# A change to a kernel

A Trainium2 kernel in raw Bass. Each change is traced through the code before it is run; then its result is given, and at the end why.

## The inputs

From the reference program:

~~~python
D_MODEL = 1024
BATCH = 1
SEQ = 512
DEPTH = 1
GRID_W = 64
NA_HEADS = 8
NA_HEAD_DIM = 64
NA_WIDTH = NA_HEADS * NA_HEAD_DIM
WIN_H_MAX = 8
WIN_W = 16
GLA_HEADS = 4
GLA_DK = 64
GLA_DV = 128
GLA_KEY_WIDTH = GLA_HEADS * GLA_DK
GLA_VAL_WIDTH = GLA_HEADS * GLA_DV
GLA_GATE_RANK = 16
GLA_GATE_NORMALIZER = 16.0
GLA_CHUNK = 64
MIX_WIDTH = NA_WIDTH + GLA_VAL_WIDTH
IN_SIZES = (NA_WIDTH, NA_WIDTH, NA_WIDTH, GLA_KEY_WIDTH, GLA_KEY_WIDTH, GLA_VAL_WIDTH, GLA_VAL_WIDTH, GLA_GATE_RANK, GLA_GATE_RANK)
IN_PROJ_WIDTH = sum(IN_SIZES)
N_GROUPS = 4
EXPERTS_PER_GROUP = 8
N_EXPERTS = N_GROUPS * EXPERTS_PER_GROUP
TOP_K_IN_GROUP = 2
D_FF_EXPERT = 512
RMS_EPS = 1e-6
kernel_name = 'hybrid_na_gla_hiermoe_encoder'
_drawn_inputs = setup_inputs
def setup_inputs(seed: int = 0) -> dict:
    key = jax.random.key(seed)
    ks = jax.random.split(key, 20)
    nrm = lambda k, shape, scale: jax.random.normal(k, shape, jnp.float32) * scale
    L = DEPTH
    return {
        'x': nrm(ks[0], (BATCH, SEQ, D_MODEL), 1.0),
        'norm_mix_g': 1.0 + nrm(ks[1], (L, D_MODEL), 0.01),
        'w_in': nrm(ks[2], (L, D_MODEL, IN_PROJ_WIDTH), D_MODEL ** -0.5),
        'w_g2_f': nrm(ks[3], (L, GLA_GATE_RANK, GLA_KEY_WIDTH), GLA_GATE_RANK ** -0.5),
        'b_g_f': nrm(ks[4], (L, GLA_KEY_WIDTH), 0.1),
        'w_g2_b': nrm(ks[5], (L, GLA_GATE_RANK, GLA_KEY_WIDTH), GLA_GATE_RANK ** -0.5),
        'b_g_b': nrm(ks[6], (L, GLA_KEY_WIDTH), 0.1),
        'gla_norm_g': 1.0 + nrm(ks[7], (L, GLA_DV), 0.01),
        'rpb': nrm(ks[8], (L, NA_HEADS, 2 * WIN_H_MAX - 1, 2 * WIN_W - 1), 0.02),
        'w_out': nrm(ks[9], (L, MIX_WIDTH, D_MODEL), MIX_WIDTH ** -0.5),
        'norm_ffn_g': 1.0 + nrm(ks[10], (L, D_MODEL), 0.01),
        'w_grp': nrm(ks[11], (L, D_MODEL, N_GROUPS), D_MODEL ** -0.5),
        'b_grp': nrm(ks[12], (L, N_GROUPS), 0.01),
        'w_exp': nrm(ks[13], (L, D_MODEL, N_EXPERTS), D_MODEL ** -0.5),
        'b_exp': nrm(ks[14], (L, N_EXPERTS), 0.01),
        'w_gate': nrm(ks[15], (L, N_EXPERTS, D_MODEL, D_FF_EXPERT), D_MODEL ** -0.5),
        'w_up': nrm(ks[16], (L, N_EXPERTS, D_MODEL, D_FF_EXPERT), D_MODEL ** -0.5),
        'w_down': nrm(ks[17], (L, N_EXPERTS, D_FF_EXPERT, D_MODEL), D_FF_EXPERT ** -0.5),
        'final_norm_g': 1.0 + nrm(ks[18], (D_MODEL,), 0.01),
    }
def setup_inputs(seed=0):
    import zlib
    import numpy as np
    out = dict(_drawn_inputs(seed))
    spreads = {}
    factors = {'norm_mix_g': 2.865,
     'b_g_f': 2.755,
     'gla_norm_g': 6.659,
     'rpb': 8.0,
     'norm_ffn_g': 3.817,
     'b_grp': 5.223,
     'b_exp': 5.499,
     'final_norm_g': 5.814}
    for name, (base, spread) in spreads.items():
        noise = np.random.default_rng([zlib.crc32(name.encode()), seed]).standard_normal(out[name].shape)
        drawn = base * np.exp(spread * noise) if base else spread * noise
        out[name] = __import__('jax').numpy.asarray(drawn.astype(out[name].dtype))
    for name, factor in factors.items():
        out[name] = (out[name] * factor).astype(out[name].dtype)
    return out
~~~

## The kernel

This version passes the check below. Parts that the changes do not touch are left out, as marked.

~~~python
from contextlib import ExitStack
import concourse.bass as bass
from concourse import mybir
ALU = mybir.AluOpType
ACT = mybir.ActivationFunctionType
AX = mybir.AxisListType
F32 = mybir.dt.float32
BF16 = mybir.dt.bfloat16
U32 = mybir.dt.uint32
I32 = mybir.dt.int32
P = 128
D = 1024
T = 512
TT = T // P
KC = D // P
# ... lines 16 to 18 left out
NA_HEADS, NA_DIM = 8, 64
# ... lines 20 to 23 left out
NKEY = KEY_W * ROWS
# ... lines 25 to 35 left out
EXPERTS = GROUPS * PER_GROUP
FF = 512
FC = FF // P
SLOTS = 64
RING = 3
UNITS = 11
SETS = 4
LAST = EXPERTS - 1
PIECES = 4
HALVED = range(25, LAST)
EPS = 1e-6
# ... lines 47 to 49 left out
UNIT_BANKS = 2
GV_UNITS = range(1, 5)
# ... lines 52 to 60 stand in the diff
def landed(e, of_halved, of_3):
    return sum(of_halved if n in HALVED else of_3 if n == 3 else 16 for n in range(e % SETS, e + 1, SETS))
def ff_chunk(k):
    return slice(256 * (k // 2) + k % 2, 256 * (k // 2) + 256, 2)
def words(kib):
    return int(kib * 256)
def mixer_and_moe(nc, x, x_T, rpb, w_in, w_g2, b_g, gla_g, g_mix, w_out, g_ffn_T, w_r, b_r, w_gate, w_up, w_down, g_fin,
                  c_small, c_mask, c_scan, c_tok, out, limit=8):
    with ExitStack() as ctx:
        arena = ctx.enter_context(nc.sbuf_tensor("arena", [P, words(219)], F32))
        pbank = [ctx.enter_context(nc.psum_tensor(f"bank{i}", [P, 512], F32)) for i in range(8)]
# ... lines 72 to 74 left out
        y_tok = nc.dram_tensor("y_tok", [2 * T * 2, D // 2], F32).ap()
        def sem(name):
            return ctx.enter_context(nc.semaphore(name))
        def at(kib, *shape):
            n = 1
            for s in shape:
                n *= s
            v = arena[:, words(kib):words(kib) + n]
            if len(shape) == 2:
                return v.rearrange("p (a b) -> p a b", b=shape[1])
            if len(shape) == 3:
                return v.rearrange("p (a b c) -> p a b c", b=shape[1], c=shape[2])
            return v
        hT = at(0, KC, T)
        w_buf = [at(16, KC, 512), at(32, KC, 512)]
        bias = at(48, NA_HEADS, 3, NKEY)
# ... lines 91 to 128 left out
        junk2 = at(209, D // 2)
# ... lines 130 to 134 left out
        gfb = at(128, D)
# ... lines 136 to 138 left out
        def take(n):
            v = small[:, pos[0]:pos[0] + n]
            pos[0] += n
            return v
        ident, upper, causal, iota, iota1 = take(128), take(128), take(64), take(SLOTS), take(SLOTS)
        gmix, bg = take(8), take(4)
        b_r_sb = take(LG)
        gffn = take(KC)
        ssq, root, rstd = take(TT), take(TT), take(TT)
        dec = take(4 * NCH).rearrange("p (m n) -> p m n", m=4)
        oss, oroot, orstd = (take(16).rearrange("p (t h) -> p t h", t=TT) for _ in range(3))
        nmax, psum_, rsum = (take(32).rearrange("p (u h) -> p u h", h=2) for _ in range(3))
        ssq2 = take(2 * TT).rearrange("p (t h) -> p t h", h=2)
        root2, rstd2 = take(TT), take(TT)
# ... lines 153 to 158 stand in the diff
        def rtake(*shape):
            n = 1
# ... lines 161 to 179 left out
        hidT = at(205, 2, 2, SLOTS)
        hid = [at(206 + i, 256) for i in range(RING)]
        y_sb = [at(209 + 2 * i, 512) for i in range(RING)]
        pick = [at(215 + 0.5 * i, TT * SLOTS // 2).bitcast(BF16).rearrange("p (t s) -> p t s", t=TT)
                for i in range(RING)]
# ... lines 185 to 191 left out
        def gate_and_up(e, k, cols):
            gate = gate_unit(e)[:, k, cols]
            step = words(unit_kib[(3 * e + 1) % UNITS] - unit_kib[3 * e % UNITS])
            return bass.AP(gate.tensor, gate.offset, [gate.ap[0], [step, 2], gate.ap[-1]])
        def down_unit(e):
# ... lines 197 to 206 stand in the diff
        row_lo, row_hi = tok_c[:, 0:TT].unsqueeze(2), tok_c[:, TT:2 * TT].unsqueeze(2)
        row_odd, half_col = tok_c[:, 2 * TT:2 * TT + 1], tok_c[:, 2 * TT + 1:]
        later = extra[:, 80:84].unsqueeze(2)
        sooner = extra[:, 84:88].unsqueeze(2)
        page = extra[:, 88:96].rearrange("p (t k) -> p t k", k=2)
        by_slot = [at(207 + 0.5 * k, TT * SLOTS // 2).bitcast(BF16).rearrange("p (t s) -> p t s", t=TT) for k in range(2)]
        by_expert = [at(208 + 1.25 * k, TT * 5 * EXPERTS // 2).bitcast(BF16).rearrange("p (t a e) -> p t a e", t=TT, a=5)
                     for k in range(2)]
# ... lines 215 to 220 stand in the diff
        g_sil = at(132, FF)
        g_hid = at(134, FF)
        g_hidT = at(136, FC, P)
        g_cw = at(138, TT, EXPERTS)
        g_col = at(139, TT, 1)
# ... lines 226 to 231 left out
        sumsq_done, ms_done, root_done, rstd_done = sem("sumsq_done"), sem("ms_done"), sem("root_done"), sem("rstd_done")
# ... lines 233 to 247 left out
        s_done, s_added, nmax_done = sem("s_done"), sem("s_added"), sem("nmax_done")
        exp_done, rsum_done, p_scaled = sem("exp_done"), sem("rsum_done"), sem("p_scaled")
# ... lines 250 to 256 stand in the diff
        route_step, cdiff_done, cexp_done = sem("route_step"), sem("cdiff_done"), sem("cexp_done")
        first_picked, picked = sem("first_picked"), sem("picked")
# ... lines 259 to 262 left out
        last_gu_in, last_d_in = [sem(f"last_gu_in{i}") for i in range(PIECES)], [sem(f"last_d_in{i}") for i in range(2)]
        y_stored = [sem(f"y_stored{i}") for i in range(RING)]
        xt_done, xt_evicted, gu_done, sil_done = sem("xt_done"), sem("xt_evicted"), sem("gu_done"), sem("sil_done")
        hid_done, ht_done, ht_evicted, d_done, y_evicted = (sem("hid_done"), sem("ht_done"), sem("ht_evicted"),
                                                            sem("d_done"), sem("y_evicted"))
# ... lines 268 to 274 stand in the diff
            sem("a_T"), sem("a_copied"), sem("a_w"), sem("a_gu"), sem("a_sil"), sem("a_hid"), sem("a_d"), sem("a_acc"),
            sem("a_cw"))
        x_d = x.rearrange("b (t p) d -> (b t) p d", p=P)
        out_d = out.rearrange("b (t p) d -> (b t) p d", p=P)
# ... lines 279 to 286 left out
        halves = [slice(0, KC // 2), slice(KC // 2, KC)]
        all_k = slice(0, KC)
# ... lines 289 to 292 left out
        def _(sp):
# ... lines 294 to 350 left out
            def load_over_residual(t):
# ... lines 352 to 354 left out
                sp.wait_ge(sumsq_done, TT + 2 * (t + 1))
# ... lines 356 to 381 left out
            sp.wait_ge(d_done, LAST - 3)
            for part in range(PIECES):
                ks = slice(part * KC // PIECES, (part + 1) * KC // PIECES)
                sp.dma_start(gate_unit(LAST)[:, ks], wg_d[LAST][:, ks]).then_inc(last_gu_in[part], 16)
                sp.dma_start(up_unit(LAST)[:, ks], wu_d[LAST][:, ks]).then_inc(last_gu_in[part], 16)
            sp.wait_ge(gu_done, LAST - 2)
            for h in range(2):
                sp.dma_start(down_unit(LAST)[:, 2 * h:2 * h + 2].rearrange("p c d -> p (c d)"),
                             wd_d[LAST][:, h]).then_inc(last_d_in[h], 16)
            sp.wait_ge(d_done, EXPERTS - 2)
            sp.dma_start(gfb, g_fin.broadcast_to((P, D))).then_inc(gf_in, 16)
            for i in range(RING):
                sp.wait_ge(y_stored[i], 16 * len(range(i, LAST, RING)))
            for t in range(TT):
                for k in (1, 0):
                    sp.dma_start(got[k][:, t], y_tok_d[k, t]).then_inc(pages_in[t], 16)
            sp.wait_ge(most_done, 1)
            general = sp.value_load(most[0:1, 0:1], min_val=0, max_val=T)
            with sp.If(general > limit):
                sp.wait_ge(d_done, EXPERTS)
                with sp.Fori(0, EXPERTS) as e:
                    sp.wait_ge(a_acc, TT * 2 * e + 1)
# ... lines 404 to 416 stand in the diff
        @block.tensor
        def _(pe):
# ... lines 419 to 689 left out
            def pick_rows(e, t0, t1):
# ... lines 691 to 694 left out
                for t in range(t0, t1):
                    if e == 0:
                        pe.wait_ge(parts_done, 2 * (t + 1))
                    for k in range(KC):
                        for i in range(3):
                            mm = pe.matmul(pbank[3][:, k * SLOTS:(k + 1) * SLOTS], h2_part[t][i][:, k], pick[e % RING][:, t],
# ... lines 701 to 703 left out
            def last_hot_T():
                pe.wait_ge(picked, EXPERTS)
                for t in range(TT):
                    mm = pe.transpose(pbank[3][:, t * P:(t + 1) * P], last_hot[:, t], ident)
                mm.then_inc(xt_done, 1)
            def residual_rows(t, half):
                for i in range(3):
# ... lines 711 to 716 stand in the diff
                    if e not in HALVED:
                        pe.wait_ge(wu_in[e % SETS], landed(e, 32, 32))
# ... lines 719 to 733 stand in the diff
                            pe.matmul(both[:, 0], xT[:, k], gate_unit(e)[:, k, cols], start=(k == 0), stop=False)
                            mm = pe.matmul(both[:, 1], xT[:, k], up_unit(e)[:, k, cols], start=False, stop=(k == KC - 1))
# ... lines 736 to 738 left out
            def hidden_T(e):
                pe.wait_ge(hid_done, e + 1)
                pe.nop(nofuse=True)
                for cc in range(2):
                    mm = pe.transpose(pbank[4][:, cc * P:(cc + 1) * P], hid[e % RING][:, cc:256:2], ident)
                mm.then_inc(ht_done, 1)
            def down(e):
                pe.wait_ge(ht_evicted, e + 1)
                if e < LAST:
                    pe.wait_ge(wd_in[e % SETS], landed(e, 16, 32))
                for kc in range(FC):
# ... lines 750 to 756 stand in the diff
            def destinations():
                pe.wait_ge(rows_split, 1)
# ... lines 759 to 780 left out
            def later_rows(t):
                pe.wait_ge(pages_in[t], 32)
                for half in range(2):
                    pe.matmul(pbank[SHARE_BANK[2 * t + half]][:], later_diag[:, t], got[1][:, t, half * 512:(half + 1) * 512],
                              start=False, stop=False)
            def last_rows(t):
                for half in range(2):
                    rows = slice(64 * half, 64 * half + 64)
                    pe.matmul(pbank[SHARE_BANK[2 * t + half]][:], last_pick[rows, t], y_sb[LAST % RING][rows],
                              start=False, stop=True).then_inc(share_done, 1)
            for e in range(EXPERTS):
                gate_up(e)
                if e == 0:
# ... lines 794 to 821 stand in the diff
                for t in range(TT):
                    for g in range(2):
                        if 2 * t + g >= 1:
                            pe.wait_ge(a_copied, 2 * t + g)
                        for k in range(4):
                            for i in range(3):
                                mm = pe.matmul(pbank[0][:, k * P:(k + 1) * P], h2_part[t][i][:, 4 * g + k], ident_b,
# ... lines 829 to 831 left out
                with pe.Fori(0, EXPERTS) as e:
                    pe.wait_ge(a_w, 48 * e + 48)
                    for t in range(TT):
                        c = TT * e + t
                        for g in range(2):
                            for k in range(KC):
                                mm = pe.matmul(pbank[1 + g][:], g_hT[t][:, k], (up_unit(LAST) if g else gate_unit(LAST))[:, k],
# ... lines 839 to 842 left out
                        for k in range(FC):
                            mm = pe.transpose(pbank[3][:, k * P:(k + 1) * P], g_hid[:, ff_chunk(k)], ident)
# ... lines 845 to 853 left out
        def _(act):
            def scaled_copy(dst, src, scale):
                return nc.scalar.activation(dst, src, ACT.Identity, scale=scale)
            for t in range(TT):
                act.wait_ge(x_in_sb[t], 16)
                nc.scalar.activation(junk[:, t], x1[:, t], ACT.Square, accum_out=ssq[:, t:t + 1]).then_inc(sumsq_done, 1)
                act.wait_ge(ms_done, t + 1)
                nc.scalar.activation(root[:, t:t + 1], ssq[:, t:t + 1], ACT.Sqrt).then_inc(root_done, 1)
# ... lines 862 to 866 left out
            for m in range(4):
                act.wait_ge(gates_done, m + 1)
                nc.scalar.activation(gz[:, m], pbank[6 + m % 2][:], ACT.Identity, bias=bg[:, m:m + 1]).then_inc(z_done, 1)
# ... lines 870 to 872 left out
            nc.scalar.activation(gE, gd, ACT.Exp, scale=-1.0).then_inc(soft_step, 1)
            act.wait_ge(soft_step, 2)
            nc.scalar.activation(gd, gE, ACT.Ln, bias=1.0).then_inc(soft_step, 1)
            act.wait_ge(rstd_done, TT)
# ... lines 877 to 883 left out
            nc.scalar.activation(gE, gd, ACT.Exp, scale=1.0 / 16).then_inc(decay_exps, 1)
            nc.scalar.activation(gz, gd, ACT.Exp, scale=-1.0 / 16).then_inc(decay_exps, 1)
            act.wait_ge(d3_done, 2)
            act.wait_ge(q_rel_done, 1)
            nc.scalar.activation(gE, gd, ACT.Exp, scale=1.0 / 16).then_inc(decay_exps, 1)
            gbn = gb.rearrange("p m (n i) -> p m n i", i=CHUNK)
            nc.scalar.activation(dec[:, 0:2], gbn[:, 0:2, :, CHUNK - 1], ACT.Exp, scale=1.0 / 16).then_inc(decay_exps, 1)
            nc.scalar.activation(dec[:, 2:4], gbn[:, 2:4, :, 0], ACT.Exp, scale=1.0 / 16).then_inc(decay_exps, 1)
            gla_q_evict(3)
            act.wait_ge(k_rel_done, 1)
            nc.scalar.activation(gz, gb, ACT.Exp, scale=1.0 / 16).then_inc(decay_exps, 1)
            act.wait_ge(bias_done, 3 * NA_HEADS)
            for t in range(TT):
                act.wait_ge(unit_done, 10 + t)
                nc.scalar.copy(rg[:, t], pbank[(9 + t) % 2][:])
                nc.scalar.activation(r_exp[:, t], pbank[(9 + t) % 2][:], ACT.Exp, scale=-1.0).then_inc(unit_evicted, 1)
# ... lines 900 to 911 left out
            for m in range(4):
                act.wait_ge(unit_done, 14 + m)
                nc.scalar.activation(na_q[:, m].rearrange("p (w r) -> p w r", r=ROWS),
                                     pbank[(13 + m) % 2][:].rearrange("p (r w) -> p w r", w=GRID_W),
                                     ACT.Identity, scale=NA_DIM ** -0.5).then_inc(unit_evicted, 1)
# ... lines 917 to 931 left out
            nc.scalar.activation(oroot, oss, ACT.Sqrt).then_inc(oroot_done, 1)
# ... lines 933 to 965 left out
            def square(t, half):
                act.wait_ge(x1_done, 2 * t + half + 1)
                act.wait_ge(sumsq_done, TT + 2 * t + half)
                nc.scalar.activation(junk2, x1[:, t, half * 512:(half + 1) * 512], ACT.Square, scale=D ** -0.5,
                                     accum_out=ssq2[:, t, half:half + 1]).then_inc(sumsq_done, 1)
            def square_root(t):
                act.wait_ge(ms_done, TT + t + 1)
                nc.scalar.activation(root2[:, t:t + 1], ssq2[:, t, 0:1], ACT.Sqrt).then_inc(root_done, 1)
# ... lines 974 to 1020 left out
            nc.scalar.activation(oroot[:, 0, 0:1], oss[:, 0, 0:1], ACT.Silu)
            def silu(e):
# ... lines 1023 to 1038 stand in the diff
            general = act.value_load(most[0:1, 0:1], min_val=0, max_val=T)
            with act.If(general > limit):
# ... lines 1041 to 1046 left out
                with act.Fori(0, EXPERTS) as e:
                    for t in range(TT):
                        c = TT * e + t
                        act.wait_ge(a_gu, c + 1)
                        nc.scalar.activation(g_sil, pbank[1][:], ACT.Silu, scale=rstd2[:, t:t + 1]).then_inc(a_sil, 1)
                        act.wait_ge(a_T, c + 2 * TT + 1)
                        nc.scalar.copy(g_hidT.rearrange("p a b -> p (a b)"), pbank[3][:]).then_inc(a_copied, 1)
# ... lines 1054 to 1070 stand in the diff
                    nc.vector.tensor_scalar(gx[:, k], x_raw[:, k], gmix[:, k:k + 1], None, ALU.mult).then_inc(gx_done, 1)
            dve.wait_ge(lr_in, 32)
            for t in range(TT):
                dve.wait_ge(sumsq_done, t + 1)
                nc.vector.tensor_scalar(ssq[:, t:t + 1], ssq[:, t:t + 1], 1.0 / D, EPS, ALU.mult, ALU.add).then_inc(ms_done, 1)
                dve.wait_ge(root_done, t + 1)
                nc.vector.reciprocal(rstd[:, t:t + 1], root[:, t:t + 1]).then_inc(rstd_done, 1)
                dve.wait_ge(rstd_done, t + 1)
                nc.vector.tensor_scalar(rstd_diag[:, t], ident, rstd[:, t:t + 1], None, ALU.mult).then_inc(diag_done, 1)
# ... lines 1080 to 1083 left out
            tt(lr, pbank[0][:], rstd_row, ALU.mult).then_inc(unit_evicted, 1)
# ... lines 1085 to 1090 left out
            for m in range(4):
                src, dst = (gz[:, m], gb[:, m]) if m < 2 else (gz[:, m, ::-1], gb[:, m, ::-1])
                nc.vector.tensor_tensor_scan(dst, scan_keep, src, 0.0, ALU.mult, ALU.add).then_inc(scan_done, 1)
# ... lines 1094 to 1109 left out
            tt(per_dir(q_rel), per_dir(gE), same_dirs(gq), ALU.mult).then_inc(q_rel_done, 1)
# ... lines 1111 to 1115 left out
            tt(per_dir(q_exp), per_dir(gz), same_dirs(gq), ALU.mult).then_inc(q_exp_done, 1)
            for t in range(TT):
                dve.wait_ge(unit_evicted, 10 + t)
                nc.vector.tensor_scalar(r_exp[:, t], r_exp[:, t], 1.0, None, ALU.add).then_inc(r_step, 1)
# ... lines 1120 to 1122 left out
                tt(rg[:, t], rg[:, t], r_exp[:, t], ALU.mult).then_inc(r_step, 1)
# ... lines 1124 to 1126 left out
                tt(rv, rv, gain, ALU.mult).then_inc(rg_done, 1)
# ... lines 1128 to 1135 left out
            for s in range(NCH - 1):
# ... lines 1137 to 1139 left out
                for d in range(2):
                    n, nxt = (s, s + 1) if d == 0 else (NCH - 1 - s, NCH - 2 - s)
                    for hp in range(HP):
# ... lines 1143 to 1146 left out
                        else:
                            nc.vector.scalar_tensor_tensor(s_prev[:, m, nxt], s_prev[:, m, n], dec[:, m, n:n + 1], new,
                                                           ALU.mult, ALU.add).then_inc(state_used, 1)
            dve.wait_ge(oss_done, 16)
            nc.vector.tensor_scalar(oss, oss, 1.0 / DV, EPS, ALU.mult, ALU.add).then_inc(o_norm_step, 1)
# ... lines 1152 to 1173 left out
            tt(wr_sb, wr_sb, gffn.unsqueeze(2).broadcast_to((P, KC, LG)), ALU.mult).then_inc(router_ready, 1)
            dve.wait_ge(bias_done, 3 * NA_HEADS)
            def scale_probs(u):
# ... lines 1177 to 1179 left out
                tt(probs[u % 4], probs[u % 4], rsum[:, u].unsqueeze(2).broadcast_to((P, 2, NKEY)), ALU.mult).then_inc(p_scaled, 1)
            for i in range(NU + 5):
# ... lines 1182 to 1186 left out
                if i % 2 == 0 and i >= 6:
# ... lines 1188 to 1190 left out
                    tt(xv, xv, pbank[GLA_BANK[j]][:], ALU.add).then_inc(og_added, 1)
                if i < NU:
# ... lines 1193 to 1196 left out
                    for par in range(2):
                        tt(probs[i % 4][:, par], pbank[2 + 2 * (i % 2) + par][:, 0:NKEY], bias[:, 2 * pair + par, BIAS_VAR[b]],
                           ALU.add).then_inc(s_added, 1)
# ... lines 1200 to 1208 left out
            def route_groups(t0, t1):
                dve.wait_ge(lg_done, t1)
                for t in range(t0, t1):
                    nc.vector.scalar_tensor_tensor(lg[:, t], pbank[6 + t % 2][:, 0:LG], rstd2[:, t:t + 1], b_r_sb, ALU.mult,
                                                   ALU.add).then_inc(lg_evicted, 1)
# ... lines 1214 to 1220 left out
            def route_experts(t0, t1):
# ... lines 1222 to 1240 left out
                tt(both_b[:, ts], hot[0][:, ts], hot[1][:, ts], ALU.add).then_inc(both_done, n)
# ... lines 1242 to 1249 left out
            def split_rstd():
                tt(gexp, lg[:, :, 0:GROUPS], gtop[:, :, 0:1].broadcast_to((P, TT, GROUPS)), ALU.subtract).then_inc(cdiff_done, 1)
                tt(ediff, etop[:, :, 1:2], etop[:, :, 0:1], ALU.subtract).then_inc(cdiff_done, 1)
# ... lines 1253 to 1259 left out
            def residual(t, half):
                dve.wait_ge(wo_done, 2 * t + half + 1)
                xv = x1[:, t, half * 512:(half + 1) * 512]
                tt(xv, xv, pbank[2 * (t % 2) + half][:], ALU.add).then_inc(x1_done, 1)
            def mean_square(t):
                dve.wait_ge(sumsq_done, TT + 2 * (t + 1))
                nc.vector.scalar_tensor_tensor(ssq2[:, t, 0:1], ssq2[:, t, 0:1], EPS, ssq2[:, t, 1:2], ALU.add,
                                               ALU.add).then_inc(ms_done, 1)
            def inverse_root(t):
                dve.wait_ge(root_done, TT + t + 1)
                nc.vector.reciprocal(rstd2[:, t:t + 1], root2[:, t:t + 1]).then_inc(rstd_done, 1)
# ... lines 1271 to 1322 left out
            def slots_and_weights():
# ... lines 1324 to 1332 left out
                tt(later, eid[:, :, 0:1], eid[:, :, 1:2], ALU.is_gt)
                then(tt(sooner, eid[:, :, 0:1], eid[:, :, 1:2], ALU.is_lt))
                nc.vector.scalar_tensor_tensor(page[:, :, 0:1], later, float(2 * T // 256), row_lo, ALU.mult, ALU.add)
                then(nc.vector.scalar_tensor_tensor(page[:, :, 1:2], later, float(-2 * T // 256), row_hi, ALU.mult, ALU.add))
                for k in range(2):
                    m = tt(by_expert[k][:, :, 0], hot[k], page[:, :, k:k + 1].broadcast_to((P, TT, EXPERTS)), ALU.mult)
# ... lines 1339 to 1341 left out
            def weights():
                dve.wait_ge(cexp_done, 1)
                then(nc.vector.tensor_reduce(gsum, gexp, AX.X, ALU.add))
                dve.wait_ge(cexp_done, 2)
                then(nc.vector.tensor_scalar(eden, eexp, 1.0, None, ALU.add))
                then(tt(eden, eden, gsum, ALU.mult))
                then(nc.vector.reciprocal(comb[:, :, 0:1], eden))
                then(tt(comb[:, :, 1:2], comb[:, :, 0:1], eexp, ALU.mult))
                tt(part, comb, later.broadcast_to((P, TT, 2)), ALU.mult)
                then(tt(comb_by, comb, sooner.broadcast_to((P, TT, 2)), ALU.mult))
                tt(comb_by[:, :, 0:1], comb_by[:, :, 0:1], part[:, :, 1:2], ALU.add)
                then(tt(comb_by[:, :, 1:2], comb_by[:, :, 1:2], part[:, :, 0:1], ALU.add))
            def rows_T_evict(e):
                dve.wait_ge(xt_done, e + 1)
                tt(xT, pbank[3][:].rearrange("p (k t) -> p k t", k=KC), gffn.unsqueeze(2).broadcast_to((P, KC, SLOTS)),
# ... lines 1357 to 1375 stand in the diff
                                                       ALU.is_equal, ALU.mult)
# ... lines 1377 to 1382 stand in the diff
                nc.vector.tensor_reduce(rstd_slot, pbank[7][:, 2 * EXPERTS:5 * EXPERTS].rearrange("p (i e) -> p e i", i=3), AX.X,
                                        ALU.add).then_inc(rows_joined, 1)
                nc.vector.scalar_tensor_tensor(tab_f, pbank[7][:, 0:EXPERTS], 256.0, half_col.broadcast_to((P, EXPERTS)),
                                               ALU.mult, ALU.add).then_inc(rows_joined, 1)
                dve.wait_ge(rows_joined, 2)
                tt(tab_f, tab_f, pbank[7][:, EXPERTS:2 * EXPERTS], ALU.add).then_inc(rows_joined, 1)
# ... lines 1389 to 1391 left out
            for e in range(EXPERTS):
                if 1 <= e < LAST:
# ... lines 1394 to 1397 left out
                if e < LAST:
                    rows_T_evict(e + 1)
# ... lines 1400 to 1414 stand in the diff
            with dve.If(general > limit):
                dve.wait_ge(d_done, EXPERTS)
                for t in range(TT):
                    x2_by_chunk = x2[:, t].rearrange("p (k q) -> p k q", k=KC)
                    nc.vector.tensor_scalar(g_cw[:, t], hot[0][:, t], comb[:, t, 0:1], None, ALU.mult).then_inc(a_cw, 1)
                    tt(x2_by_chunk, h2_part[t][0], h2_part[t][1], ALU.add).then_inc(a_cw, 1)
                    dve.wait_ge(a_cw, 4 * t + 2)
                    nc.vector.scalar_tensor_tensor(g_cw[:, t], hot[1][:, t], comb[:, t, 1:2], g_cw[:, t], ALU.mult,
                                                   ALU.add).then_inc(a_cw, 1)
                    tt(x2_by_chunk, x2_by_chunk, h2_part[t][2], ALU.add).then_inc(a_cw, 1)
                dve.wait_ge(a_cw, 4 * TT)
                nc.vector.tensor_copy(x2[:, 0, 0:1], x2[:, 0, 0:1]).then_inc(a_acc, 1)
                with dve.Fori(0, EXPERTS) as e:
                    dve.wait_ge(a_acc, 2 * TT * e + 1)
                    nc.vector.tensor_copy(g_col, g_cw[:, :, bass.ds(e, 1)]).then_inc(a_col, 1)
                    dve.wait_ge(a_col, e + 1)
                    for t in range(TT):
# ... lines 1432 to 1436 left out
                        for hf in range(2):
                            acc = x2[:, t, hf * 512:(hf + 1) * 512]
                            nc.vector.scalar_tensor_tensor(acc, pbank[4 + hf][:], g_col[:, t], acc, ALU.mult,
                                                           ALU.add).then_inc(a_acc, 1)
# ... lines 1441 to 1459 stand in the diff
            for k in range(KC):
                nc.gpsimd.tensor_tensor(hT[:, k], gx[:, k], rstd_row, ALU.mult).then_inc(hT_done, 1)
            pool.wait_ge(bias_in, 16 * NA_HEADS + 16)
            for h in range(NA_HEADS):
                for v in range(3):
# ... lines 1465 to 1467 left out
                    nc.gpsimd.tensor_tensor(bias[:, h, v].rearrange("p (j r) -> p j r", r=ROWS), run,
                                            mask[:, v].rearrange("p (j r) -> p j r", r=ROWS), ALU.add).then_inc(bias_done, 1)
# ... lines 1470 to 1493 left out
            for e in range(LAST):
                pool.wait_ge(y_evicted, e + 1)
# ... lines 1496 to 1504 stand in the diff
    c[:, 0:128] = np.eye(P)
# ... lines 1506 to 1562 left out
~~~

## The check

Each version is built for the chip and then run in the instruction-level simulator with its race detector on. The run must end, and the outputs must be finite and agree with the reference within bounds. A version can fail by a data race, a semaphore race, a deadlock, NaN or inf, wrong values, a read of memory that it has not written, or a refusal by the build. The simulator fills memory that was never written with NaN and refuses most reads of bytes that still belong to an earlier tile.

## Change 1, to the kernel above

~~~diff
--- before.py
+++ after.py
@@ -52,9 +52,10 @@
 X_PIECES = [(0, 1), (1, 2), (2, 4), (4, 6), (6, 8)]
 LR_TURN = 3
 GLA_BANK = [0] * 6 + [2, 3]
-POOL_TILES = 2
+GATE_BANK, DOWN_BANK = [0, 1], [5, 6]
+MIXED = 1
 Y_BANK = [7, 1]
-SHARE_BANK = [0, 2, 5, 7, 3, 4, 1, 6]
+SHARE_BANK = [2, 7, 0, 5, 3, 1, 4, 6]
 IN_NQ, IN_NK, IN_NV, IN_GQK, IN_GV, IN_GR, IN_LR = 0, 512, 1024, 1536, 2048, 2560, 3072
 def unit_bank(n):
     return 2 + n - GV_UNITS[0] if n in GV_UNITS else n % UNIT_BANKS
@@ -153,6 +154,7 @@
         ssq3, root3, rstd3 = take(TT), take(TT), take(TT)
         comb = take(2 * TT).rearrange("p (t k) -> p t k", k=2)
         most = take(1).bitcast(I32)
+        eps = take(1)
         assert pos[0] <= 768
         rt = at(211, 768)
         rpos = [0]
@@ -197,10 +199,9 @@
             return at(unit_kib[(3 * e + 2) % UNITS], FC, D)
         got = [at(0, TT, D), at(16, TT, D)]
         last_hot, last_pick, later_diag = at(132, TT, P), at(134, TT, P), at(136, TT, P)
-        ident_b = at(140, P // 2).bitcast(BF16)
         res = at(163, TT, D)
         x2 = at(144, TT, D)
-        junk3 = at(32, TT, D)
+        junk3, x2g = at(32, TT, D), at(48, TT, D)
         extra = at(218, 256)
         tab_f, tab_u = extra[:, 0:32], extra[:, 32:64].bitcast(U32)
         tok_c = extra[:, 64:64 + 2 * TT + 2]
@@ -215,6 +216,7 @@
         rstd_slot = extra[:, 112:112 + EXPERTS]
         rstd_part = [extra[:, 144 + 2 * i:146 + 2 * i].bitcast(BF16) for i in range(3)]
         rstd_rest = [extra[:, 152 + 4 * i:156 + 4 * i] for i in range(2)]
+        ident_b = extra[:, 160:160 + P // 2].bitcast(BF16)
         comb_by = extra[:, 96:104].rearrange("p (t k) -> p t k", k=2)
         part = extra[:, 104:112].rearrange("p (t k) -> p t k", k=2)
         g_hT = [at(64 + 4 * t, KC, P) for t in range(TT)]
@@ -250,7 +252,7 @@
         pT_done, pT_evicted, pv_done, yn_evicted = sem("pT_done"), sem("pT_evicted"), sem("pv_done"), sem("yn_evicted")
         wout_in, g2_in, gf_in = sem("wout_in"), sem("g2_in"), sem("gf_in")
         wo_done, x1_done = sem("wo_done"), sem("x1_done")
-        xr_done, res_pool = sem("xr_done"), sem("res_pool")
+        x2g_done, res_act = sem("x2g_done"), sem("res_act")
         lg_evicted, gu_half_done = sem("lg_evicted"), sem("gu_half_done")
         hi_done, rest_done, mid_done, parts_done = sem("hi_done"), sem("rest_done"), sem("mid_done"), sem("parts_done")
         h2T_done, h2T_act, h2T_vec, lg_done = sem("h2T_done"), sem("h2T_act"), sem("h2T_vec"), sem("lg_done")
@@ -268,7 +270,7 @@
         pages_in, page_cleared = [sem(f"pages_in{t}") for t in range(TT)], sem("page_cleared")
         last_picked, share_done = sem("last_picked"), sem("share_done")
         rows_split, rows_summed, rows_joined, dest_done = sem("rows_split"), sem("rows_summed"), sem("rows_joined"), sem("dest_done")
-        x2_done = sem("x2_done")
+        x2_done, mix_step = sem("x2_done"), sem("mix_step")
         res_done, out_stored = sem("res_done"), sem("out_stored")
         a_col = sem("a_col")
         a_T, a_copied, a_w, a_gu, a_sil, a_hid, a_d, a_acc, a_cw = (
@@ -404,13 +406,14 @@
                     sp.dma_start(gate_unit(LAST), wg_d[e]).then_inc(a_w, 16)
                     sp.dma_start(up_unit(LAST), wu_d[e]).then_inc(a_w, 16)
                     sp.dma_start(down_unit(LAST).rearrange("p (h c) d -> p h (c d)", h=2), wd_d[e]).then_inc(a_w, 16)
-            for t in range(TT):
-                if t < POOL_TILES:
-                    sp.wait_ge(res_pool, t + 1)
-                else:
-                    sp.wait_ge(res_done, t + 1 - POOL_TILES)
+            for t in range(TT - 1):
+                sp.wait_ge(res_act, t + 1)
                 sp.dma_start(out_d[t], res[:, t]).then_inc(out_stored, 16)
-            sp.wait_ge(out_stored, 16 * TT)
+            for half in range(2):
+                cols = slice(half * 512, (half + 1) * 512)
+                sp.wait_ge(res_done, half + 1)
+                sp.dma_start(out_d[TT - 1][:, cols], res[:, TT - 1, cols]).then_inc(out_stored, 16)
+            sp.wait_ge(out_stored, 16 * (TT + 1))
             sp.wait_ge(page_cleared, 16)
             for t in range(TT):
                 sp.wait_ge(pages_in[t], 32)
@@ -711,6 +714,10 @@
                     pe.matmul(pbank[SHARE_BANK[2 * t + half]][:], ident_b,
                               h2_part[t][i][:, halves[half]].rearrange("p k q -> p (k q)"), start=(i == 0), stop=False)
             def gate_up(e):
+                if e in (LAST - 2, LAST - 1):
+                    residual_rows(0, e - LAST + 2)
+                if e == LAST:
+                    residual_rows(1, 0)
                 pe.wait_ge(xt_evicted, e + 1)
                 if e < LAST:
                     pe.wait_ge(wg_in[e % SETS], landed(e, 32, 64))
@@ -719,15 +726,19 @@
                 for k in range(KC):
                     if e in HALVED and k == KC // 2:
                         pe.wait_ge(wu_in[e % SETS], landed(e, 32, 32))
-                    if e == LAST and k == KC - KC // PIECES:
+                    if e == LAST and k == 2:
+                        pe.wait_ge(y_evicted, LAST)
+                        residual_rows(1, 1)
+                    if e == LAST and k == 4:
                         last_hot_T()
-                        for half in range(2):
-                            residual_rows(0, half)
+                    if e == LAST and k == 6:
+                        pe.wait_ge(last_picked, 1)
+                        residual_rows(2, 0)
                     if e == LAST and k % (KC // PIECES) == 0:
                         pe.wait_ge(last_gu_in[k // (KC // PIECES)], 32)
                     for half in range(2):
                         cols = slice(half * 256, (half + 1) * 256)
-                        both = pbank[e % RING][64 * half:64 * half + 64, :].rearrange("p (g f) -> p g f", g=2)
+                        both = pbank[GATE_BANK[e % 2]][64 * half:64 * half + 64, :].rearrange("p (g f) -> p g f", g=2)
                         if not wrapped(e):
                             mm = pe.matmul(both, xT[:, k], gate_and_up(e, k, cols), start=(k == 0), stop=(k == KC - 1))
                         else:
@@ -750,7 +761,7 @@
                     if e == LAST and kc % 2 == 0:
                         pe.wait_ge(last_d_in[kc // 2], 16)
                     for half in range(2):
-                        mm = pe.matmul(pbank[5 + e % RING][64 * half:64 * half + 64, :], hidT[:, kc % 2, kc // 2],
+                        mm = pe.matmul(pbank[DOWN_BANK[e % 2]][64 * half:64 * half + 64, :], hidT[:, kc % 2, kc // 2],
                                        down_unit(e)[:, kc, half * 512:(half + 1) * 512],
                                        start=(kc == 0), stop=(kc == FC - 1))
                 mm.then_inc(d_done, 1)
@@ -794,28 +805,23 @@
                     destinations()
                 if e < LAST:
                     pick_rows(e + 1, 0, TT - 1)
-                if e == LAST:
-                    pe.wait_ge(y_evicted, LAST)
-                    residual_rows(1, 0)
                 hidden_T(e)
                 if e == LAST:
-                    residual_rows(1, 1)
+                    residual_rows(2, 1)
                 if e < LAST:
                     pick_rows(e + 1, TT - 1, TT)
                 if e == 2:
                     pe.wait_ge(rows_joined, 3)
                 down(e)
-            pe.wait_ge(last_picked, 1)
-            for half in range(2):
-                residual_rows(2, half)
+            later_rows(0)
+            residual_rows(3, 0)
             pe.wait_ge(y_evicted, EXPERTS)
-            for half in range(2):
-                residual_rows(3, half)
-            later_rows(0)
-            for t in range(TT):
+            last_rows(0)
+            residual_rows(3, 1)
+            last_rows(1)
+            for t in range(2, TT):
+                later_rows(t)
                 last_rows(t)
-                if t + 1 < TT:
-                    later_rows(t + 1)
             pe.wait_ge(most_done, 1)
             general = pe.value_load(most[0:1, 0:1], min_val=0, max_val=T)
             with pe.If(general > limit):
@@ -1023,16 +1029,16 @@
                 act.wait_ge(gu_done, e + 1)
                 if e == 0:
                     act.wait_ge(rows_joined, 1)
-                nc.scalar.activation(hid[e % RING], pbank[e % RING][:, 0:256], ACT.Silu,
+                nc.scalar.activation(hid[e % RING], pbank[GATE_BANK[e % 2]][:, 0:256], ACT.Silu,
                                      scale=rstd_slot[:, e:e + 1]).then_inc(sil_done, 1)
             def hidden_T_evict(e):
                 act.wait_ge(ht_done, e + 1)
                 nc.scalar.copy(hidT.rearrange("p c h t -> p (c h t)"), pbank[4][:, 0:256]).then_inc(ht_evicted, 1)
             for e in range(EXPERTS):
-                silu(e)
                 if e == LAST:
                     act.wait_ge(xt_done, EXPERTS + 1)
                     nc.scalar.copy(last_pick.rearrange("p t q -> p (t q)"), pbank[3][:]).then_inc(last_picked, 1)
+                silu(e)
                 hidden_T_evict(e)
             nc.scalar.activation(oroot[:, 0, 0:1], oss[:, 0, 0:1], ACT.Sqrt)
             act.wait_ge(most_done, 1)
@@ -1054,17 +1060,18 @@
             for t in range(TT):
                 act.wait_ge(x2_done, 2 * (t + 1))
                 nc.scalar.activation(junk3[:, t], x2[:, t], ACT.Square, accum_out=ssq3[:, t:t + 1]).then_inc(sumsq_done, 1)
-                act.wait_ge(ms_done, 2 * TT + t + 1)
-                nc.scalar.activation(root3[:, t:t + 1], ssq3[:, t:t + 1], ACT.Sqrt).then_inc(root_done, 1)
-                if t < POOL_TILES:
-                    act.wait_ge(rstd_done, 2 * TT + t + 1)
-                    act.wait_ge(sumsq_done, 3 * TT + t + 1)
-                    nc.scalar.activation(junk3[:, t], x2[:, t], ACT.Identity, scale=rstd3[:, t:t + 1]).then_inc(xr_done, 1)
+                act.wait_ge(sumsq_done, 3 * TT + t + 1)
+                nc.scalar.activation(root3[:, t:t + 1], ssq3[:, t:t + 1], ACT.Sqrt, scale=1.0 / D, bias=eps).then_inc(root_done, 1)
+                if t >= 1:
+                    act.wait_ge(rstd_done, 2 * TT + t)
+                    act.wait_ge(x2g_done, t)
+                    nc.scalar.activation(res[:, t - 1], x2g[:, t - 1], ACT.Identity, scale=rstd3[:, t - 1:t]).then_inc(res_act, 1)
         @block.vector
         def _(dve):
             def tt(out_, a, b, op):
                 return nc.vector.tensor_tensor(out_, a, b, op)
             nc.vector.memset(ones_f, 1.0)
+            nc.vector.memset(eps, EPS)
             for c, (k0, k1) in enumerate(X_PIECES):
                 dve.wait_ge(xw_in[c], 48 if c == 0 else 32)
                 for k in range(k0, k1):
@@ -1357,19 +1364,17 @@
                    ALU.mult).then_inc(xt_evicted, 1)
             def hidden(e):
                 dve.wait_ge(sil_done, e + 1)
-                nc.vector.scalar_tensor_tensor(hid[e % RING], pbank[e % RING][:, 256:512], rstd_slot[:, e:e + 1], hid[e % RING],
+                nc.vector.scalar_tensor_tensor(hid[e % RING], pbank[GATE_BANK[e % 2]][:, 256:512], rstd_slot[:, e:e + 1], hid[e % RING],
                                                ALU.mult, ALU.mult).then_inc(hid_done, 1)
             def y_evict(e):
                 dve.wait_ge(d_done, e + 1)
                 if e >= RING:
                     dve.wait_ge(y_stored[e % RING], 16 * (e // RING))
-                nc.vector.tensor_copy(y_sb[e % RING], pbank[5 + e % RING][:]).then_inc(y_evicted, 1)
+                nc.vector.tensor_copy(y_sb[e % RING], pbank[DOWN_BANK[e % 2]][:]).then_inc(y_evicted, 1)
             def last_one_hots():
                 slots_twice = iota1.unsqueeze(1).broadcast_to((P, 2, SLOTS))
                 for t in range(TT):
                     w = comb_by[:, t, 1:2]
-                    if t == 0:
-                        nc.vector.tensor_copy(ident_b, ident)
                     nc.vector.tensor_scalar(later_diag[:, t], ident, w, None, ALU.mult)
                     m = nc.vector.scalar_tensor_tensor(last_hot[:, t].rearrange("p (h s) -> p h s", h=2), slots_twice,
                                                        code[:, t, LAST:], w.unsqueeze(1).broadcast_to((P, 2, SLOTS)),
@@ -1377,6 +1382,7 @@
                 m.then_inc(picked, 1)
             rows_T_evict(0)
             slots_and_weights()
+            nc.vector.tensor_copy(ident_b, ident)
             pick_slots(1)
             def join_destinations():
                 dve.wait_ge(rows_summed, 1)
@@ -1400,15 +1406,18 @@
                 if e == LAST - 1:
                     last_one_hots()
                 y_evict(e)
-            def final_norm(t):
-                dve.wait_ge(sumsq_done, 3 * TT + t + 1)
-                nc.vector.tensor_scalar(ssq3[:, t:t + 1], ssq3[:, t:t + 1], 1.0 / D, EPS, ALU.mult, ALU.add).then_inc(ms_done, 1)
+            def final_root(t):
                 dve.wait_ge(root_done, 2 * TT + t + 1)
                 nc.vector.reciprocal(rstd3[:, t:t + 1], root3[:, t:t + 1]).then_inc(rstd_done, 1)
-                dve.wait_ge(rstd_done, 2 * TT + t + 1)
-                if t >= POOL_TILES:
-                    nc.vector.scalar_tensor_tensor(res[:, t], x2[:, t], rstd3[:, t:t + 1], gfb, ALU.mult,
-                                                   ALU.mult).then_inc(res_done, 1)
+            def last_tile():
+                t = TT - 1
+                tt(x2g[:, t], x2[:, t], gfb, ALU.mult).then_inc(mix_step, 1)
+                final_root(t)
+                dve.wait_ge(rstd_done, 3 * TT)
+                dve.wait_ge(mix_step, 3)
+                for half in range(2):
+                    cols = slice(half * 512, (half + 1) * 512)
+                    nc.vector.tensor_scalar(res[:, t, cols], x2g[:, t, cols], rstd3[:, t:t + 1], None, ALU.mult).then_inc(res_done, 1)
             dve.wait_ge(gf_in, 16)
             dve.wait_ge(most_done, 1)
             general = dve.value_load(most[0:1, 0:1], min_val=0, max_val=T)
@@ -1441,19 +1450,39 @@
                 dve.wait_ge(a_acc, 2 * TT * EXPERTS + 1)
                 for t in range(TT):
                     nc.vector.tensor_copy(x2[:, t, 0:1], x2[:, t, 0:1]).then_inc(x2_done, 2)
-                for t in range(TT):
-                    final_norm(t)
+                dve.wait_ge(x2_done, 2 * TT)
+                nc.vector.memset(g_col, 0.0).then_inc(mix_step, 2)
+                dve.wait_ge(mix_step, 2)
+                for t in range(TT - 1):
+                    final_root(t)
+                last_tile()
             with dve.If(general < limit + 1):
-                for t in range(TT):
+                def add_up(t):
                     dve.wait_ge(pages_in[t], 32)
                     for half in range(2):
                         cols = slice(half * 512, (half + 1) * 512)
                         dve.wait_ge(share_done, 2 * t + half + 1)
-                        nc.vector.scalar_tensor_tensor(x2[:, t, cols], got[0][:, t, cols], comb_by[:, t, 0:1],
-                                                       pbank[SHARE_BANK[2 * t + half]][:], ALU.mult, ALU.add).then_inc(x2_done, 1)
-                    if t >= 1:
-                        final_norm(t - 1)
-                final_norm(TT - 1)
+                        rest_of_it = pbank[SHARE_BANK[2 * t + half]][:]
+                        if t == MIXED:
+                            tt(x2[:, t, cols], got[0][:, t, cols], rest_of_it, ALU.add).then_inc(x2_done, 1)
+                        else:
+                            nc.vector.scalar_tensor_tensor(x2[:, t, cols], got[0][:, t, cols], comb_by[:, t, 0:1], rest_of_it,
+                                                           ALU.mult, ALU.add).then_inc(x2_done, 1)
+                dve.wait_ge(pages_in[MIXED], 32)
+                nc.vector.tensor_scalar(got[1][:, MIXED], got[1][:, MIXED], comb_by[:, MIXED, 1:2], None,
+                                        ALU.mult).then_inc(mix_step, 1)
+                dve.wait_ge(mix_step, 1)
+                nc.vector.scalar_tensor_tensor(got[0][:, MIXED], got[0][:, MIXED], comb_by[:, MIXED, 0:1], got[1][:, MIXED],
+                                               ALU.mult, ALU.add).then_inc(mix_step, 1)
+                add_up(0)
+                dve.wait_ge(mix_step, 2)
+                add_up(1)
+                final_root(0)
+                add_up(2)
+                final_root(1)
+                add_up(3)
+                final_root(2)
+                last_tile()
         @block.gpsimd
         def _(pool):
             pool.wait_ge(row_copied, 1)
@@ -1496,9 +1525,9 @@
                 nc.gpsimd.indirect_dma_start(y_tok, bass.IndirectOffsetOnAxis(ap=tab_u[:, e:e + 1], axis=0), y_sb[e % RING], None,
                                              bounds_check=last_row, oob_is_err=False).then_inc(y_stored[e % RING], 16)
             pool.wait_ge(gf_in, 16)
-            for t in range(POOL_TILES):
-                pool.wait_ge(xr_done, t + 1)
-                nc.gpsimd.tensor_tensor(res[:, t], junk3[:, t], gfb, ALU.mult).then_inc(res_pool, 1)
+            for t in range(TT - 1):
+                pool.wait_ge(x2_done, 2 * (t + 1))
+                nc.gpsimd.tensor_tensor(x2g[:, t], x2[:, t], gfb, ALU.mult).then_inc(x2g_done, 1)
 def constants():
     import numpy as np
     c = np.zeros((P, 448), np.float32)
~~~

### Trace

1. Hunks in the diff's order.
- Constants: `GATE_BANK` [0,1], `DOWN_BANK` [5,6], `MIXED` 1, new `SHARE_BANK` [2,7,0,5,3,1,4,6].
- Memory: `eps` is one word of `small`; `x2g` is at 48 KiB; `ident_b` moves into `extra[:, 160:224]`.
- Semaphores: `x2g_done`, `res_act` and `mix_step` are added; `xr_done` and `res_pool` go.
- SP: three whole-tile stores on `res_act`, two half stores on `res_done`.
- PE: residual matmuls spread over experts 29 to 31; two gate banks and two down banks; `later_rows(1)` dropped.
- ACT: `last_pick` copied before `silu(31)`; final square, root with `bias=eps`, and scaling of tiles 0 to 2.
- DVE: `eps` memset; `ident_b` copied earlier; `final_root`, `last_tile`, `add_up`, and mixing of tile 1.
- Pool: `x2g` for tiles 0 to 2.

2. Space. The visible `take` calls reach 734 words with `eps`, against 768 allowed (NCH = 8, LG = 40). `extra` is 256 words at 218 KiB and ends exactly at the arena's 219. `rstd_rest` ends at word 160 and `ident_b` runs 160 to 224, so the printed views do not overlap. `c_small` carries 448 constant columns, below `eps`. The printed lines show no clash.

3. Who writes `ident_b` and `eps` before they are read? DVE copies `ident` after `slots_and_weights()`. PE first reads it in `residual_rows(0, 0)` at e = 29, having passed `pe.wait_ge(xt_evicted, 29)` at e = 28. That increment belongs to a DVE instruction after the copy, and the Trainium skill describes the VectorE queue as strict FIFO. `eps` is set at DVE's start; ACT reads it after many waits on later DVE work. Both close.

4. Do two gate banks suffice? At e = 2, `gate_up(2)` writes bank 0, last read by `silu(0)` and `hidden(0)`. PE has passed `pe.wait_ge(hid_done, 2)` in `hidden_T(1)`, and hidden waits for silu. At e = 31 bank 1 was used by expert 29, whose hid_done is also covered. Closed.

5. Do two down banks suffice? `down(e)` overwrites the bank of e-2. `hidden_T(e)` needs hid_done e+1. The exact line calling `hidden(e)` is left out, but within DVE's iteration e it follows `y_evict(e-1)`, so y of e-2 has been read. At e = 31 bank 6 held expert 29. Closed on that basis.

6. Residual banks, in PE order.
- e = 29, bank 2: no printed expert work uses it now.
- e = 30, bank 7: its routing reads ended at `rows_joined` 3, awaited at e = 2.
- e = 31 start, bank 0: hid_done 31 has been met.
- k = 2, bank 5: `pe.wait_ge(y_evicted, LAST)` means y 30 is out. DVE reaches that eviction after `rows_T_evict(31)`, fed by PE's iteration 30, so there is no cycle.
- k = 4, transposes into bank 3: xt_evicted 32 was awaited, and they raise xt_done to 33, the value ACT needs.
- k = 6, bank 3 again, after `last_picked` 1. ACT now copies before `silu(31)`, so it does not wait for the gate group that PE is still issuing. The old order would have made a cycle; the new one does not.
- After `hidden_T(31)`, bank 1; after `down(31)`, bank 4, whose eviction is ht_evicted 32; after y_evicted 32, bank 6.
Each group starts at i == 0 in its own bank, so no has_written clear hits a neighbour.

7. Shares. `last_rows` runs t = 0, 1, 2, 3 and share_done goes 2, 4, 6, 8, matching `2 * t + half + 1`. `y_sb[1]` of expert 31 is ready after y_evicted 32. Tile 1 gets no `later_rows`; DVE forms `got[1]*comb_by[1]`, waits mix_step 1, adds `got[0]*comb_by[0]`, waits mix_step 2 and adds the bank. The algebra agrees, and PE never reads `got[1][:, 1]`.

8. Final counts. sumsq_done stands at 12 before the tail, and `3 * TT + t + 1` gives 13 to 16. root_done is 9 to 12. ACT at t = 1 waits rstd_done 9, given by `final_root(0)` after root_done 9, issued earlier by ACT. At t = 3 it waits 11, from `final_root(2)`, which needs only root 2. `rstd_done` 12 follows `final_root(3)`. res_act reaches 3, res_done 2, out_stored 80 = 16 * 5. No deadlock. The square root uses sum/D + EPS, as before.

9. `x2g` and Pool. Pool waits `x2_done` 2, 4, 6 and `gf_in`, then raises `x2g_done`; ACT waits for it. Earlier unit data at 48 KiB depends on `unit_kib`, left out, but x2_done 2 follows share_done 2, after all of PE's expert matmuls in program order. The printed lines give no conflict.

10. Same-engine dependencies of DVE's tail. The sequence is:
`add_up(3)`: two instructions write `x2[:, 3, 0:512]` and `x2[:, 3, 512:1024]`, x2_done 7 and 8.
`final_root(2)`: `dve.wait_ge(root_done, 2 * TT + t + 1)`, that is 11, then a reciprocal.
`last_tile()`: `tt(x2g[:, t], x2[:, t], gfb, ALU.mult)` with t = 3, reading both halves.
Which wait proves the two writes complete? root_done 11 comes from ACT's root of tile 2, which rests on x2_done 6, not 8. No wait stands between the reciprocal and the `tt`. root_done 12 would imply x2_done 8, but it is awaited in `final_root(3)`, after that `tt`.

11. Could queue order close it? The Trainium skill says the pipeline drain does not make a same-engine read-after-write safe and calls for a semaphore. It also measured that one intervening DVE op removed the stale read, and a reciprocal intervenes here, so silicon may well return right data. That is an observation about timing, not a semaphore edge. The code itself waits even in comparable places: `a_cw` at 4t + 2 with an instruction between, `mix_step` 1 and 2, and `x2_done` 2 * TT in the general branch before `last_tile`. The general < limit + 1 branch has no such wait. The read is unordered by any semaphore.

12. Other new DVE reads. `rstd3` is covered by rstd_done 12, `x2g[:, 3]` by mix_step 3 (2 + 1 on either branch), and `got[0][:, 1]` by mix_step 2. ACT's `ssq3` is covered by its new sumsq_done wait. These close.

13. Weighing. Banks, counts and values hold. The remaining fault is step 10's read of `x2[:, 3]` behind x2_done 6 only, on every schedule of the ordinary branch. A detector that demands a semaphore for same-engine dependencies would report it; one that credits in-order execution would pass it. The forecast is a data race on `x2`.

Verdict before the run: it fails with a data race (chance of passing: 24 in 100).

### Result

The version passed the check.

## Why change 1 passed

A near version deadlocked:

~~~text
DeadlockException: Deadlock detected!
simulate(): machine quiescent with 36 timeline(s) still parked — deadlock:
  core 0 I-354: parked on SemWait { wait: SyncWait { sync_type: semaphore, id: 228, ant_name: Some("d_done"), wait_mode: sem_ge_imm, wait_value: Some(32), wait_reg: None }, receive_overhead_ns: 0 }
  core 0 I-5552: parked on SemWait { wait: SyncWait { sync_type: semaphore, id: 235, ant_name: Some("last_picked"), wait_mode: sem_ge_imm, wait_value: Some(1), wait_reg: None }, receive_overhead_ns: 29 }
[cut]
~~~

From that version to this one:

~~~diff
--- before.py
+++ after.py
@@ -1036,8 +1036,8 @@
                 nc.scalar.copy(hidT.rearrange("p c h t -> p (c h t)"), pbank[4][:, 0:256]).then_inc(ht_evicted, 1)
             for e in range(EXPERTS):
-                silu(e)
                 if e == LAST:
                     act.wait_ge(xt_done, EXPERTS + 1)
                     nc.scalar.copy(last_pick.rearrange("p t q -> p (t q)"), pbank[3][:]).then_inc(last_picked, 1)
+                silu(e)
                 hidden_T_evict(e)
             nc.scalar.activation(oroot[:, 0, 0:1], oss[:, 0, 0:1], ACT.Sqrt)
@@ -1452,5 +1452,5 @@
                     nc.vector.tensor_copy(x2[:, t, 0:1], x2[:, t, 0:1]).then_inc(x2_done, 2)
                 dve.wait_ge(x2_done, 2 * TT)
-                nc.vector.tensor_copy(root3, x2[:, 0, 0:TT]).then_inc(mix_step, 2)
+                nc.vector.memset(g_col, 0.0).then_inc(mix_step, 2)
                 dve.wait_ge(mix_step, 2)
                 for t in range(TT - 1):
~~~

The easiest place to break was expert 31. At k == 6 of `gate_up`, PE runs `pe.wait_ge(last_picked, 1)` before it may write bank 3, and only afterwards finishes the matmuls that bring `gu_done` to 32. ACT raises `last_picked` with its copy out of bank 3, while `silu` begins with `act.wait_ge(gu_done, e + 1)`. The rule, read from the code: ACT's copy must stand before `silu(31)`. It does, and the copy needs only `xt_done` 33, which `last_hot_T()` reaches at k == 4.

The near version called `silu(e)` first. ACT then waited for `gu_done` 32, PE for `last_picked` 1, and neither could move. The message shows I-5552 parked on `last_picked` at 1, which is the PE wait at k == 6. I-354, parked on `d_done` at 32, is likely a downstream victim, since `down(31)` is never reached. The ACT wait falls in the cut part.

The unwaited read of `x2[:, 3]` in `last_tile` was not reached: two choices for each of 512 tokens over 32 experts put `most` at 32 or more, above `limit=8`, so the general < limit + 1 branch is skipped. `final_root(2)` puts a reciprocal between the writes in `add_up(3)` and `tt(x2g[:, t], x2[:, t], gfb, ALU.mult)`. The Trainium skill reports that one intervening DVE op removed the stale read. The pass does not reveal the detector's exact rule.

On a chip. No chip run of this version is shown, and a pass in the simulator leaves that open.

The trace in hindsight. The forecast was wrong through step 13, which did not ask whether the ordinary branch runs. Step 10 rightly found that `dve.wait_ge(root_done, 2 * TT + t + 1)` at 11 proves only `x2_done` 6. Step 11 then cited the measurement that one intervening DVE op removes the stale read, saw the reciprocal there, and counted it as timing, not as a semaphore edge. That the detector demands one was assumed without checking. Step 13 turned this into a fault "on every schedule" of the ordinary branch, but nothing showed that this branch runs.

The printed lines showed the gap before the run: `limit=8`, against 512 tokens with `TOP_K_IN_GROUP` 2 over 32 experts, so `general > limit` holds and the branch with `add_up(3)`, then `final_root(2)` with its reciprocal, then `last_tile()` is skipped. The places cited as comparable do not prove the need for a wait here. `mix_step` 1 guards a result with no DVE instruction between the writer and the reader. In the ordinary branch `mix_step` 2 is awaited after the two DVE instructions of `add_up(0)`, which shows that the code waits there and does not by itself show whether one is required in `last_tile`.

Step 6 did reach the riskiest place and closed it correctly, cycle included. Recounting confirms 734 words in `small`, `out_stored` 80 and `res_act` 3.

To carry over. When a PE wait is placed inside a matmul group, check that the engine it waits on is not itself waiting for that group to end. For a VectorE read-after-write without a wait or an explicit drain, check that its branch runs on these inputs before calling it a certain race.
